# A change to a kernel

A Trainium2 kernel in Tile for eight cores. Each change is traced through the code before it is run; then its result is given, and at the end why.

## The inputs

From the reference program:

~~~python
D_MODEL = 1024
BATCH = 1
SEQ = 512
DEPTH = 2
CTX_LEN = 256
GRID_W = 64
HEAD_DIM = 64
N_HEADS_A = (D_MODEL // 2) // HEAD_DIM
N_KV_A = N_HEADS_A // 4
GQA_GROUP = N_HEADS_A // N_KV_A
WINDOW = 128
BLOCK = 128
BAND = BLOCK + 2 * WINDOW
CONV_CH = D_MODEL // 4
CONV_W = 3
DIFF_DIM = 32
N_HEADS_C = (D_MODEL // 4) // (2 * DIFF_DIM)
N_EXPERTS = 16
EXPERT_FF = D_MODEL
CAPACITY_FACTOR = 2
ROPE_THETA = 10000.0
EPS = 1e-6
NEG_INF = -1e30
A_Q = N_HEADS_A * HEAD_DIM
A_KV = N_KV_A * HEAD_DIM
C_QK = N_HEADS_C * 2 * DIFF_DIM
C_V = N_HEADS_C * 2 * DIFF_DIM
PROJ_SPLITS = (A_Q, A_KV, A_KV, CONV_CH, CONV_CH, CONV_CH, C_QK, C_QK, C_V)
PROJ_DIM = A_Q + 2 * A_KV + 3 * CONV_CH + 2 * C_QK + C_V
MIX_DIM = A_Q + CONV_CH + C_V
kernel_name = 'hybrid_parallel_heads_ec_moe_dit'
_drawn_inputs = setup_float32
def setup_float32(seed: int = 0) -> dict:
    key = jax.random.key(0)
    ks = jax.random.split(key, 20)
    D = D_MODEL
    f32 = jnp.float32
    def nrm(k, shape, s):
        return jax.random.normal(k, shape, f32) * s
    return {
        'x': nrm(ks[0], (BATCH, SEQ, D), 1.0),
        'c': nrm(ks[1], (BATCH, D), 1.0),
        'ctx': nrm(ks[2], (BATCH, CTX_LEN, D), 1.0),
        'c_ctx': nrm(ks[3], (D,), 1.0),
        'w_ada': nrm(ks[4], (DEPTH, D, 6 * D), 0.5 * D ** -0.5),
        'b_ada': nrm(ks[5], (DEPTH, 6 * D), 0.02),
        'norm1': 1.0 + nrm(ks[6], (DEPTH, D), 0.02),
        'norm2': 1.0 + nrm(ks[7], (DEPTH, D), 0.02),
        'w_in': nrm(ks[8], (DEPTH, D, PROJ_DIM), D ** -0.5),
        'w_out': nrm(ks[9], (DEPTH, MIX_DIM, D), MIX_DIM ** -0.5),
        'attn_sink': nrm(ks[10], (DEPTH, N_HEADS_A), 0.5),
        'conv_w': nrm(ks[11], (DEPTH, CONV_W, CONV_CH), CONV_W ** -0.5),
        'diff_lambda': nrm(ks[12], (DEPTH, 4, DIFF_DIM), 0.1),
        'diff_subln': 1.0 + nrm(ks[13], (DEPTH, 2 * DIFF_DIM), 0.02),
        'router': nrm(ks[14], (DEPTH, D, N_EXPERTS), D ** -0.5),
        'w_gate': nrm(ks[15], (DEPTH, N_EXPERTS, D, EXPERT_FF), D ** -0.5),
        'w_up': nrm(ks[16], (DEPTH, N_EXPERTS, D, EXPERT_FF), D ** -0.5),
        'w_down': nrm(ks[17], (DEPTH, N_EXPERTS, EXPERT_FF, D), EXPERT_FF ** -0.5),
        'norm_final': 1.0 + nrm(ks[18], (D,), 0.02),
    }
def setup_float32(seed=0):
    import zlib
    import numpy as np
    out = dict(_drawn_inputs(seed))
    spreads = {}
    factors = {'norm1': 5.367,
     'norm2': 6.235,
     'attn_sink': 8.0,
     'diff_subln': 190.915,
     'norm_final': 23.819,
     'diff_lambda': 2.739}
    for name, (base, spread) in spreads.items():
        noise = np.random.default_rng([zlib.crc32(name.encode()), seed]).standard_normal(out[name].shape)
        drawn = base * np.exp(spread * noise) if base else spread * noise
        out[name] = __import__('jax').numpy.asarray(drawn.astype(out[name].dtype))
    for name, factor in factors.items():
        out[name] = (out[name] * factor).astype(out[name].dtype)
    return out
def setup_inputs():
    return {k: jnp.asarray(v).astype(jnp.bfloat16) for k, v in setup_float32(0).items()}
~~~

## The kernel

This version passes the check below. Parts that the changes do not touch are left out, as marked.

~~~python
import math
from contextlib import ExitStack
import ml_dtypes
import numpy as np
import concourse.bass as bass
import concourse.tile as tile
from concourse import mybir
F32 = mybir.dt.float32
BF = mybir.dt.bfloat16
I32 = mybir.dt.int32
ALU = mybir.AluOpType
ACT = mybir.ActivationFunctionType
AX = mybir.AxisListType
G8 = [list(range(8))]
EPS = 1e-6
NEG = -1e30
AXES = ("core_a", "core_b", "hbm")
NPBF = ml_dtypes.bfloat16
DEPTH = 3
def input_shard_spec():
    return {
        "x": (None, AXES, None),
        "ctx": (None, AXES, None),
        "w_ada": (None, None, AXES),
        "b_ada": (None, AXES),
        "w_gate": (None, AXES, None, None),
        "w_up": (None, AXES, None, None),
        "w_down": (None, AXES, None, None),
    }
def _angles(n):
    inv = 10000.0 ** (-np.arange(0, n, 2, dtype=np.float32) / np.float32(n))
    t = np.arange(512)
    row = (t // 64).astype(np.float32)
    col = (t % 64).astype(np.float32)
    return row[:, None] * inv[None, :], col[:, None] * inv[None, :]
def _rope_tables(d):
# ... lines 37 to 45 left out
    swap = np.zeros((d, d), np.float32)
# ... lines 47 to 51 left out
    return np.tile(cos, (rep, 1)), np.tile(sin, (rep, 1)), np.kron(np.eye(rep, dtype=np.float32), swap)
def _constants():
# ... lines 54 to 65 left out
    iota = np.tile(np.arange(64, dtype=np.float32), (128, 1))
# ... lines 67 to 72 left out
    i2c = np.zeros((128, 64), np.float32)
# ... lines 74 to 81 left out
    selc = np.zeros((128, 14, 128), np.float32)
# ... lines 83 to 94 left out
    for be in range(12):
# ... lines 96 to 102 left out
        selc=selc.reshape(128, 14 * 128).astype(NPBF),
        sel36=sel36.astype(NPBF),
    )
def kernel(tc, ins, outs):
# ... lines 107 to 111 left out
    V, A, PE, mm = nc.vector, nc.scalar, nc.tensor, nc.tensor.matmul
    def bc(ap, shape):
        return ap.to_broadcast(shape)
    with ExitStack() as es:
        es.enter_context(tc.manual_schedule(engines={mybir.EngineType.SP}))
        wp = es.enter_context(tc.sbuf_pool(name="wp", bufs=1))
        sp = es.enter_context(tc.sbuf_pool(name="sp", bufs=1))
        st = es.enter_context(tc.sbuf_pool(name="st", bufs=1))
        psum = {"n": 0, "wide": False}
        def psum_layout(wide):
            if "stack" in psum:
                psum["stack"].close()
            psum["stack"] = ExitStack()
            psum["pool"] = psum["stack"].enter_context(tc.psum_pool(name=f"pp{psum['n']}", bufs=1))
            psum["n"] += 1
            psum["wide"] = wide
        psum_layout(False)
        es.callback(lambda: psum["stack"].close())
        def ps(name, dt=F32):
            return psum["pool"].tile(
                [128, 1024 if dt == F32 else 2048], dt, name=name, tag="ps", bufs=3 if psum["wide"] else 2
            )
        def pb(name, dt=F32):
            if psum["wide"] and name == "warm":
                return ps(name, dt)
            second = name.startswith("po") or name in ("psqA1", "psqx1", "psc", "plg", "pb2")
            tag, bufs = (("po" if second else "pt"), 1) if psum["wide"] else ("pb", 4)
            return psum["pool"].tile([128, 512 if dt == F32 else 1024], dt, name=name, tag=tag, bufs=bufs)
        def allgather(name, dst, src, pattern, kind="repeat", sizes=None):
            sizes = sizes or ({"a": 16} if "(b a)" in pattern else None)
            with tc.collective(replica_groups=G8, shared_outs=[dst], sems=1, stream=name) as cc:
                (s,) = cc.sems
                inc = cc.remote_dma_broadcast_einops(dst, src, remote_sem=s, **{kind: pattern}, sizes=sizes)
                return cc.wait_inc(s, inc, acquire=[dst])
        def pe_order():
            return tc.manual_schedule(engines={mybir.EngineType.PE})
        def warm(cnt, src=None):
            w = pb("warm")
            for _ in range(cnt):
                mm(w[:, 0:512], ident, trib[:] if src is None else src, start=True, stop=True)
        def nosync(later, earlier, why):
            tc.add_manual_dep(
                later.ins, earlier.ins.name,
                mybir.DependencyInfo(mybir.DependencyClass.NoSync, mybir.DependencyReason.DATA),
                reason=why,
            )
        def after(later, earlier, why):
            tc.add_manual_dep(
                later.ins, earlier.ins.name,
                mybir.DependencyInfo(mybir.DependencyClass.Sync, mybir.DependencyReason.DATA),
                reason=why,
            )
        chain, gates = [], {}
        def wload(o, i):
            d = nc.sync.dma_start(out=o, in_=i)
            if len(chain) >= DEPTH:
                after(d, chain[-DEPTH], "bounded weight stream")
            chain.append(d)
            return d
        def wt(name):
            return wp.tile([128, 4096], BF, name=name, tag="w", bufs=13)
# ... lines 173 to 185 left out
        def load_win(l, between=None):
            wi = ins["w_in"][l].rearrange("(k p) n -> p k n", p=128)
            def tl(nm):
                return wt(f"win{l}{nm}")[:].rearrange("p (k n) -> p k n", k=8)
            t = tl("kk")
# ... lines 191 to 243 left out
        bfc = sp.tile([128, 396], BF, name="bfc")
        nc.sync.dma_start(out=bfc[:], in_=cst["bfc"][:, :])
        ident, ones, i2, i2c, nkb = bfc[:, 0:128], bfc[:, 128:256], bfc[:, 256:320], bfc[:, 320:384], bfc[:, 384:396]
        crow = sp.tile([16, 128], BF, name="crow")
        nc.sync.dma_start(out=crow[0:8, :], in_=ins["c"][0].rearrange("(k p) -> k p", p=128))
        nc.sync.dma_start(out=crow[8:16, :], in_=ins["c_ctx"].rearrange("(k p) -> k p", p=128))
        brow = sp.tile([12, 128], BF, name="brow")
        nc.sync.dma_start(out=brow[:], in_=ins["b_ada"].rearrange("l (k p) -> (l k) p", p=128))
        xin = st.tile([96, 1024], BF, name="xin", tag="ht")
        nc.scalar.dma_start(out=xin[0:64, :], in_=ins["x"][0, :, :])
        nc.scalar.dma_start(out=xin[64:96, :], in_=ins["ctx"][0, :, :])
        LN, EXP = "natural_log_exp_and_others", "exp_and_others"
        A.preload_act_table_set(LN)
        ada = load_ada(0)
        vrow = sp.tile([54, 128], BF, name="vrow")
# ... lines 259 to 267 left out
        sinkb = sp.tile([128, 16], BF, name="sinkb")
        lamb = sp.tile([128, 256], BF, name="lamb")
        nc.gpsimd.dma_start(out=sinkb[:], in_=ins["attn_sink"].rearrange("l h -> (l h)").partition_broadcast(128))
        nc.gpsimd.dma_start(out=lamb[:], in_=ins["diff_lambda"].rearrange("l a d -> (l a d)").partition_broadcast(128))
        epsb = sp.tile([128, 1], F32, name="epsb")
        V.memset(epsb[:], EPS)
        f32c = sp.tile([128, 384 + 64 + 96], F32, name="f32c")
        swA, swC, bd = (f32c[:, i * 128:(i + 1) * 128] for i in range(3))
        iota, ind = f32c[:, 384:448], f32c[0:2, 448:544]
        selc = sp.tile([128, 14, 128], BF, name="selc")
        sel36 = sp.tile([36, 12], BF, name="sel36")
        rope = sp.tile([128, 4, 64], F32, name="rope")
        maskt = sp.tile([128, 512], BF, name="maskt")
        trib = sp.tile([128, 512], BF, name="trib")
        rout = sp.tile([128, 2, 8, 16], BF, name="rout")
        def load_consts():
            wload(f32c[:], cst["f32c"][:, :])
            wload(
                rope[:].rearrange("p a c -> p (a c)"),
                cst["rope"][bass.ds(pid, 1), :, :].rearrange("o p f -> (o p) f"),
            )
        def load_selc():
            wload(selc[:].rearrange("p a b -> p (a b)"), cst["selc"][:, :])
# ... lines 291 to 306 left out
        def rsqrt(v, n, scale, np_=128):
            y = st.tile([128, n], F32, name="rsy", tag="rsy", bufs=2)
            t = st.tile([128, n], F32, name="rst", tag="rst", bufs=2)
            ln = A.activation(t[0:np_], v, ACT.Ln, bias=epsb[0:np_], scale=scale)
            if table:
                nosync(ln, table[-1], "table")
            A.activation(y[0:np_], t[0:np_], ACT.Exp, scale=-0.5)
            return y[0:np_]
        HALVES, PARTS = ((0, 4), (4, 8)), ((0, 5), (5, 8))
        def square(sq, n, a, b):
            A.activation(sq[:, a:b, 0:n], xT[:, a:b, 0:n], ACT.Square)
        def new_sq():
            return st.tile([128, 8, 96], BF, name="sq", tag="sq")
        def stat(sq, n):
            pss = pb("pss")
            for k in range(8):
                mm(pss[:, 0:n], ones, sq[:, k, 0:n], start=(k == 0), stop=(k == 7))
            return rsqrt(pss[:, 0:n], n, 1.0 / 1024)
        def stat_rows(sq, n):
            pss = pb("psr")
            for k in range(8):
                mm(pss[0:n, 0:1], sq[:, k, 0:n], ones[:, 0:1], start=(k == 0), stop=(k == 7))
            return rms_rows(pss, n)
        def rms_rows(pss, n):
            return rsqrt(pss[0:n, 0:1], 1, 1.0 / 1024, n)
        def scale_feat(dst, src, a_, n, k0, k1, op=ALU.mult):
            for a, b, s in [s for s in segs_all if s[0] < n]:
                V.tensor_tensor(
                    dst[:, k0:k1, a:b], src[:, :, a:b], bc(a_[:, k0:k1, s:s + 1], [128, k1 - k0, b - a]), op
                )
        def new_split():
            return st.tile([128, 8, 96], BF, name="hh", tag="hh"), st.tile([128, 8, 96], BF, name="hl", tag="hl")
        def split(hh, hl, h, n, a, b):
            A.activation(hh[:, a:b, 0:n], h[:, a:b, 0:n], ACT.Copy)
            V.tensor_tensor(hl[:, a:b, 0:n], h[:, a:b, 0:n], hh[:, a:b, 0:n], ALU.subtract)
        def by_r(dst, src, r, a, b):
            V.tensor_tensor(dst[:, a:b], src[:, a:b], bc(r.unsqueeze(1), [128, b - a, 96]), ALU.mult)
        def norm_mod(md, first, sq):
# ... lines 345 to 347 left out
            else:
                h = st.tile([128, 8, 96], F32, name="h", tag="h")
# ... lines 350 to 361 left out
        def modulation_mm(l, ada):
            pm = pb(f"pm{l}")
            for k in range(8):
                for t in range(6):
                    mm(
                        pm[:, t * 4:t * 4 + 4], ada[k // 4][:, k % 4, t * 128:(t + 1) * 128],
                        sT[:, k].rearrange("p z s -> p (z s)"), start=(k == 0 and t == 0), stop=(k == 7 and t == 5),
                    )
            return pm
        def modulation(l, pm, between=None):
            pmv = pm[:, 0:24].rearrange("p (t z s) -> p t z s", z=2, s=2)
            mo = sp.tile([128, 6, 2], F32, name=f"mo{l}")
            V.tensor_tensor(mo[:], pmv[:, :, 0], bc(bT[:, l].unsqueeze(2), [128, 6, 2]), ALU.add)
            V.tensor_tensor(mo[:], mo[:], pmv[:, :, 1], ALU.add)
            md = sp.tile([128, 8, 12], F32, name=f"md{l}")
# ... lines 377 to 383 left out
            for i, nt in ((1, n1T), (4, n2T)):
                a = sp.tile([128, 8, 2], F32, name=f"modA{l}{i}")
# ... lines 386 to 392 left out
        def router_bias(l, md):
            bh = sp.tile([128, 2, 8, 2], BF, name=f"bh{l}")
            V.tensor_copy(bh[:, 0], md["B2"])
            V.tensor_tensor(bh[:, 1], md["B2"], bh[:, 0], ALU.subtract)
            p1 = pb("pb1")
            for k in range(8):
                for z in range(2):
                    mm(p1[0:2, 0:16], bh[:, z, k, :], rout[:, l, k, :], start=(k + z == 0), stop=(k + z == 8))
            bw = sp.tile([2, 16], F32, name=f"bw{l}")
            V.tensor_copy(bw[:], p1[0:2, 0:16])
            p2 = pb("pb2")
            mm(p2[0:96, 0:16], ind, bw[:], start=True, stop=True)
            lb = sp.tile([96, 16], F32, name=f"lb{l}")
            V.tensor_copy(lb[:], p2[0:96, 0:16])
            md["lb"] = lb
        with tc.manual_schedule(
            engines={mybir.EngineType.PE, mybir.EngineType.DVE, mybir.EngineType.Activation}
        ):
            xT = sp.tile([128, 8, 96], F32, name="xT")
# ... lines 412 to 420 left out
            cT = sp.tile([128, 16], F32, name="cT")
            V.tensor_copy(cT[:], pc0[:, 0:16])
            sg = sp.tile([128, 16], F32, name="sg")
# ... lines 424 to 427 left out
            sT = sp.tile([128, 8, 2, 2], BF, name="sT")
# ... lines 429 to 431 left out
            h0 = st.tile([128, 8, 96], F32, name="h", tag="h")
# ... lines 433 to 436 left out
            bT_ = sp.tile([128, 12], F32, name="bT")
# ... lines 438 to 442 left out
            vT = sp.tile([128, 54], F32, name="vT")
# ... lines 444 to 450 left out
        sinkx = sp.tile([128, 2, 4], BF, name="sinkx")
        sinkc = sp.tile([128, 2], BF, name="sinkc")
        rowf = sp.tile([128, 2], F32, name="rowf")
        rowfc = sp.tile([128, 1], F32, name="rowfc")
        def small_rows():
            skv = sinkb[:].rearrange("p (l i h) -> p l i h", l=2, h=2)
            V.tensor_copy(sinkx[0:64], skv[0:64, :, :, 0])
            V.tensor_copy(sinkx[64:128], skv[64:128, :, :, 1])
            skc = sinkb[:, 0:8].rearrange("p (g h) -> p g h", g=2)
            for i in range(4):
                V.tensor_copy(sinkc[32 * i:32 * i + 32], skc[32 * i:32 * i + 32, :, i])
            lm = sp.tile([128, 2, 2, 32], F32, name="lm")
            lbv = lamb[:].rearrange("p (l a b d) -> p l a b d", l=2, a=2, b=2)
            lams = sp.tile([128, 2, 2], F32, name="lams")
            for l in range(2):
                V.tensor_tensor(lm[:, l], lbv[:, l, :, 0, :], lbv[:, l, :, 1, :], ALU.mult)
            V.tensor_reduce(lams[:], lm[:], AX.X, ALU.add)
            A.activation(lams[:], lams[:], ACT.Exp)
            for l in range(2):
                li = 0.8 - 0.6 * math.exp(-0.3 * l)
                V.memset(rowf[0:64, l:l + 1], 1.0)
                V.tensor_tensor(rowf[64:128, l:l + 1], lams[64:128, l, 1:2], lams[64:128, l, 0:1], ALU.subtract)
                V.tensor_scalar(rowf[64:128, l:l + 1], rowf[64:128, l:l + 1], -li, None, ALU.add)
                if l == 0:
                    for i in range(4):
                        s = slice(32 * i, 32 * i + 32)
                        if i % 2 == 0:
                            V.memset(rowfc[s], 1.0)
                        else:
                            V.tensor_tensor(rowfc[s], lams[s, 0, 1:2], lams[s, 0, 0:1], ALU.subtract)
                            V.tensor_scalar(rowfc[s], rowfc[s], -li, None, ALU.add)
        hal = sp.tile([128, 10, 8], F32, name="hal")
        V.memset(hal[:], 0.0)
        SA, SC = 64 ** -0.5, 32 ** -0.5
        def layer(l, md, win, wout, moe, mid, sq1):
# ... lines 486 to 492 left out
            def proj(o, w, nt=96):
                for k in range(8):
                    mm(o[:, 0:nt], w[:, k], hh[:, k, 0:nt], start=(k == 0), stop=False)
                    mm(o[:, 0:nt], w[:, k], hl[:, k, 0:nt], start=False, stop=(k == 7))
            def rotate(x, pr, groups):
                rt = st.tile([128, 6, 64], F32, name="rt", tag="rt")
                pv = pr[:, 0:384].rearrange("p (a b) -> p a b", b=64)
                for a, b, c in groups:
                    V.tensor_tensor(rt[:, a:b], pv[:, a:b], bc(rope[:, c + 1:c + 2], [128, b - a, 64]), ALU.mult)
                    V.tensor_tensor(x[:, a:b, 0:64], x[:, a:b, 0:64], bc(rope[:, c:c + 1], [128, b - a, 64]), ALU.mult)
                a, b = groups[0][0], groups[-1][1]
                V.tensor_tensor(x[:, a:b, 0:64], x[:, a:b, 0:64], rt[:, a:b], ALU.add)
            def swap(pr, x, groups):
                for a, b, c in groups:
                    mm(pr[:, a * 64:b * 64], swC if c else swA, x[:, a:b, 0:64], start=True, stop=True)
            def halves_out(dst, src, w):
                A.activation(dst[:, 0:w], src[:, 0:w], ACT.Copy)
                V.tensor_copy(dst[:, w:2 * w], src[:, w:2 * w])
# ... lines 511 to 513 left out
            kf = st.tile([128, 3, 96], F32, name="kf", tag="kf")
            A.activation(kf[:].rearrange("p a b -> p (a b)"), pk[:, 0:288], ACT.Copy)
            pq = ps("pq")
            qf = st.tile([128, 6, 96], F32, name="qf", tag="ht")
# ... lines 518 to 531 left out
            k2 = st.tile([128, 2, 3, 96], BF, name="k2", tag="k2")
# ... lines 533 to 544 left out
            ks = st.tile([128, 6, 96], BF, name="ks", tag="ks")
            A.activation(ks[:, 0:3].rearrange("p a b -> p (a b)"), pks[0][:, 0:288], ACT.Copy)
            ks_done = V.tensor_copy(ks[:, 3:6].rearrange("p a b -> p (a b)"), pks[1][:, 0:288])
            kall = sp.tile([128, 8, 6, 96], BF, name=f"kall{l}", tag="big1")
# ... lines 549 to 552 left out
            vs = st.tile([96, 2, 384], BF, name="vs", tag="vs")
            after(A.activation(vs[:, 0], pvv[0:96, 0:384], ACT.Copy), ks_done, "keys first")
            V.tensor_tensor(vs[:, 1], pvv[0:96, 0:384], vs[:, 0], ALU.subtract)
            vall = sp.tile([128, 6, 2, 384], BF, name=f"vall{l}", tag="big2")
# ... lines 557 to 559 left out
            )
            after(gates[f"wout{l}"], vwait, "exchange first")
            qx = st.tile([128, 2, 6, 64], BF, name="qx", tag="qx")
            qc = st.tile([128, 2, 6, 32], BF, name="qc", tag="qc")
            def split_q(a, b):
                A.activation(qx[:, 0, a:b], qf[:, a:b, 0:64], ACT.Copy)
                V.tensor_tensor(qx[:, 1, a:b], qf[:, a:b, 0:64], qx[:, 0, a:b], ALU.subtract)
                if not last:
                    A.activation(qc[:, 0, a:b], qf[:, a:b, 64:96], ACT.Copy)
                    V.tensor_tensor(qc[:, 1, a:b], qf[:, a:b, 64:96], qc[:, 0, a:b], ALU.subtract)
            def cproj(i):
                o = i * 96 if i < 5 else 0
                proj(pcv[i // 5][:, o:o + 96], win[f"c{i}"], n)
# ... lines 573 to 579 left out
            for hd in range(4):
                for z in range(2):
                    for j in range(2):
                        o = (hd % 2) * 256 + z * 128 + j * 64
                        mm(psq[hd // 2][:, o:o + 64], selc[:, (hd % 2) * 2 + j], qx[:, z, 4 + hd // 2, :], start=True, stop=True)
            qsC = st.tile([128, 4, 2, 128], BF, name="qsC", tag="scr0")
            A.activation(qsC[:, 0:2].rearrange("p a b c -> p (a b c)"), psq[0][:, 0:512], ACT.Copy)
            V.tensor_copy(qsC[:, 2:4].rearrange("p a b c -> p (a b c)"), psq[1][:, 0:512])
            gb = st.tile([128, 2, 96], F32, name="gb", tag="gb")
            up = st.tile([128, 2, 100], F32, name="up", tag="up")
            cin = st.tile([128, 2, 96], F32, name="cin", tag="cin")
            hs = st.tile([128, 2, 4], F32, name="hs", tag="hs")
            if last:
                V.memset(up[:], 0.0)
                V.memset(hs[:], 0.0)
            A.activation(cin[:, :, 0:n], pcv[0][:, 0:192].rearrange("p (a b) -> p a b", a=2)[:, :, 0:n], ACT.Copy)
            A.activation(gb[:, :, 0:n], pcv[0][:, 192:384].rearrange("p (a b) -> p a b", a=2)[:, :, 0:n], ACT.Copy)
            for c, o in ((0, 384), (1, 0)):
                for a, b, d in ((0, 64, 1), (64, 96, 67)):
                    if a < n:
                        V.tensor_tensor(up[:, c, d:d + b - a], pcv[c][:, o + a:o + b], cin[:, c, a:b], ALU.mult)
            for i, j in ((0, 1), (1, 64), (2, 67), (3, 98)):
                if not last or i < 2:
                    V.tensor_copy(hs[:, :, i:i + 1], up[:, :, j:j + 1])
            allgather("hal", hal[:, 1:9, :], hs[:].rearrange("p c j -> p (c j)"), "R p f -> S p R f")
            for h in range(4):
                proj(pq[:, h * 96:h * 96 + 96], win[f"qA{h}"], n)
            A.activation(
                qf[:, 0:4, 0:n], pq[:, 0:384].rearrange("p (a b) -> p a b", a=4)[:, :, 0:n], ACT.Copy, scale=SA
            )
            qsA = st.tile([128, 4, 2, 128], BF, name="qsA", tag="scr1")
            if l == 0:
                with tc.issue_after(ks_done.ins):
                    small_rows()
            kv_ = kall[:].rearrange("p r t (b a) -> p t b r a", a=16)
            exps = []
            def softmax_rows(S, w, sink, rf):
                ww = w + 1 if sink else w
                nm = st.tile([128, 1], F32, name="nm", tag="nm", bufs=4)
                V.tensor_reduce(nm[:], S[:, 0:ww], AX.X, ALU.max, negate=True)
                P = st.tile([128, 776], BF, name="P", tag="P", bufs=3)
                sm = st.tile([128, 1], F32, name="sm", tag="sm", bufs=4)
                exps.append(A.activation(P[:, 0:ww], S[:, 0:ww], ACT.Exp, bias=nm[:], accum_out=sm[:]))
                V.reciprocal(sm[:], sm[:])
                if rf is None:
                    V.tensor_scalar(P[:, 0:w], P[:, 0:w], sm[:], None, ALU.mult)
                else:
                    V.tensor_scalar(P[:, 0:w], P[:, 0:w], sm[:], rf, ALU.mult, ALU.mult)
                return P
            def flip(P, w):
                pt = pb("pt", BF)
                for b in range(w // 128):
                    PE.transpose(pt[:, b * 128:(b + 1) * 128], P[:, b * 128:(b + 1) * 128], ident)
                PT = st.tile([128, 768], BF, name="PT", tag="PT", bufs=3)
                A.activation(PT[:, 0:w], pt[:, 0:w], ACT.Copy)
                return PT
            def flip_sum(P, w, i2_):
                pt = pb("pt")
                for b in range(w // 128):
                    mm(pt[:, b * 64:(b + 1) * 64], P[:, b * 128:(b + 1) * 128], i2_, start=True, stop=True)
                PT = st.tile([128, 768], BF, name="PT", tag="PT", bufs=3)
                A.activation(PT[:, 0:w // 2], pt[:, 0:w // 2], ACT.Copy)
                return PT
            VA = lambda b, z, g: vall[:, b, z, g * 64:(g + 1) * 64]
            VC = lambda b, z, h: vall[:, b, z, 128 + h * 64:128 + (h + 1) * 64]
            def pv_heads(dst, PT, pitch, c0, c1, lhs, b0, nbk):
                for i in range(nbk):
                    for z in range(2):
                        mm(
                            dst, lhs(b0 + i, z), PT[:, i * pitch + c0:i * pitch + c1],
                            start=(i == 0 and z == 0), stop=(i == nbk - 1 and z == 1),
                        )
            yh = st.tile([128, 8, 96], BF, name="yh", tag="yh")
            yl = st.tile([128, 8, 96], BF, name="yl", tag="yl")
            yT = st.tile([128, 2, 96], F32, name="yT", tag="yT")
            if not last:
                qsx = st.tile([128, 1024], BF, name="qsx", tag="vs")
                qsCc = qsx[:, 0:512].rearrange("p (h z m) -> p h z m", h=4, z=2)
                qsAc = qsx[:, 512:1024].rearrange("p (g z m) -> p g z m", g=2, z=2)
            def pair_queries():
                psq = pb("psqA0"), pb("psqA1")
                for i in range(4):
                    for z in range(2):
                        for hl_ in range(2):
                            o = (i % 2) * 256 + z * 128 + hl_ * 64
                            mm(psq[i // 2][:, o:o + 64], selc[:, 8 + hl_], qx[:, z, i, :], start=True, stop=True)
                A.activation(qsA[:, 0:2].rearrange("p a b c -> p (a b c)"), psq[0][:, 0:512], ACT.Copy)
                V.tensor_copy(qsA[:, 2:4].rearrange("p a b c -> p (a b c)"), psq[1][:, 0:512])
            def ctx_queries():
                psq = pb("psqx0"), pb("psqx1")
                for hd in range(4):
                    for z in range(2):
                        for j in range(2):
                            o = hd * 128 + z * 64 + j * 32
                            mm(psq[0][:, o:o + 32], selc[:, (hd % 2) * 2 + j], qc[:, z, 4 + hd // 2, :], start=True, stop=True)
                for g in range(2):
                    for z in range(2):
                        for q in range(4):
                            o = g * 256 + z * 128 + q * 32
                            mm(psq[1][:, o:o + 32], selc[:, 8 + q % 2], qc[:, z, 2 * g + q // 2, :], start=True, stop=True)
                A.activation(qsx[:, 0:512], psq[0][:, 0:512], ACT.Copy)
                V.tensor_copy(qsx[:, 512:1024], psq[1][:, 0:512])
            def tile_C(h):
                u, hp = h // 2, (h % 2) * 64
                def score():
                    S = ps("S")
                    for z in range(2):
                        mm(S[:, 0:512], qsC[:, h, z, :], kv_[:, 2 + h, 0:4], start=(z == 0), stop=(z == 1))
                    for z in range(2):
                        mm(S[:, 512:768], qsC[:, h, z, :], kv_[:, 2 + h, 4:6], start=(z == 0), stop=(z == 1))
                    return S
                def values(PT):
                    po = pb("poC")
                    pv_heads(po[hp:hp + 64, 0:64], PT, 64, 0, 64, lambda b, z: VC(b, z, h), 0, 6)
                    V.tensor_copy(yT[hp:hp + 64, u, 0:64], po[hp:hp + 64, 0:64])
                return (
                    score, lambda S: softmax_rows(S, 768, False, rowf[:, l:l + 1]),
                    lambda P: flip_sum(P, 768, i2), values,
                )
            def tile_Cc(u):
                def score():
                    S = ps("Sc")
                    for hl_ in range(2):
                        h = 2 * u + hl_
                        for z in range(2):
                            mm(
                                S[hl_ * 64:hl_ * 64 + 64, 0:256], qsCc[:, h, z, :], kv_[:, 2 + h, 4:6],
                                start=(z == 0), stop=(z == 1),
                            )
                    return S
                def values(PT):
                    po = pb("poCc")
                    for hl_ in range(2):
                        pv_heads(
                            po[hl_ * 64:hl_ * 64 + 64, 0:32], PT, 64, hl_ * 32, hl_ * 32 + 32,
                            lambda b, z: VC(b, z, 2 * u + hl_), 4, 2,
                        )
                    V.tensor_copy(yT[:, u, 64:96], po[:, 0:32])
                return (
                    score, lambda S: softmax_rows(S, 256, False, rowfc[:]), lambda P: flip_sum(P, 256, i2c), values,
                )
            def tile_A(i):
                g = i // 2
                def score():
                    S = ps("S")
                    for z in range(2):
                        mm(S[:, 0:512], qsA[:, i, z, :], kv_[:, g, 0:4], start=(z == 0), stop=False)
                    mm(S[:, 0:512], ident, maskt[:], start=False, stop=True)
                    for z in range(2):
                        mm(S[:, 512:768], qsA[:, i, z, :], kv_[:, g, 4:6], start=(z == 0), stop=(z == 1))
                    mm(S[:, 768:769], ident, sinkx[:, l, i:i + 1], start=True, stop=True)
                    return S
                def values(PT):
                    po = pb("poA")
                    for hl_ in range(2):
                        pv_heads(
                            po[hl_ * 64:hl_ * 64 + 64, 0:64], PT, 128, hl_ * 64, hl_ * 64 + 64,
                            lambda b, z: VA(b, z, g), 0, 6,
                        )
                    A.activation(yh[:, i, 0:64], po[:, 0:64], ACT.Copy)
                    V.tensor_tensor(yl[:, i, 0:64], po[:, 0:64], yh[:, i, 0:64], ALU.subtract)
                return score, lambda S: softmax_rows(S, 768, True, None), lambda P: flip(P, 768), values
            def tile_Ac(g):
                def score():
                    S = ps("Sc")
                    for z in range(2):
                        mm(S[:, 0:256], qsAc[:, g, z, :], kv_[:, g, 4:6], start=(z == 0), stop=(z == 1))
                    mm(S[:, 256:257], ident, sinkc[:, g:g + 1], start=True, stop=True)
                    return S
                def values(PT):
                    po = pb("poAc")
                    for q in range(4):
                        pv_heads(
                            po[(q % 2) * 64:(q % 2) * 64 + 64, (q // 2) * 32:(q // 2) * 32 + 32],
                            PT, 128, q * 32, q * 32 + 32, lambda b, z: VA(b, z, g), 4, 2,
                        )
                    pov = po[:, 0:64].rearrange("p (h t) -> p h t", h=2)
                    A.activation(yh[:, 2 * g:2 * g + 2, 64:96], pov, ACT.Copy)
                    V.tensor_tensor(yl[:, 2 * g:2 * g + 2, 64:96], pov, yh[:, 2 * g:2 * g + 2, 64:96], ALU.subtract)
                return score, lambda S: softmax_rows(S, 256, True, None), lambda P: flip(P, 256), values
            def diff_norm():
                sqc = st.tile([128, 2, 96], F32, name="sqc", tag="sqc")
                A.activation(sqc[:, :, 0:n], yT[:, :, 0:n], ACT.Square)
                psc = pb("psc")
                mm(psc[:, 0:2 * n], bd, sqc[:, :, 0:n], start=True, stop=True)
                rc = rsqrt(psc[:, 0:2 * n], 2 * n, 1.0 / 64)
                sl = st.tile([128, 1], F32, name="sl", tag="sl")
                V.tensor_scalar(sl[:], slT[:, l:l + 1], 1.0 - li, None, ALU.mult)
                V.scalar_tensor_tensor(
                    yT[:, :, 0:n], yT[:, :, 0:n], sl[:], rc.rearrange("p (c t) -> p c t", c=2), ALU.mult, ALU.mult
                )
                A.activation(yh[:, 6:8, 0:n], yT[:, :, 0:n], ACT.Copy)
                V.tensor_tensor(yl[:, 6:8, 0:n], yT[:, :, 0:n], yh[:, 6:8, 0:n], ALU.subtract)
            def conv_out():
                hv = hal[:].rearrange("p r (c j) -> p r c j", c=2)
# ... lines 775 to 779 left out
                yc = st.tile([128, 2, 98], F32, name="yc", tag="yc")
                yt = st.tile([128, 2, 98], F32, name="yt", tag="yt")
                for c in range(2):
                    nc.gpsimd.tensor_scalar(yc[:, c], up[:, c, 0:98], cvT[:, l, 0, c:c + 1], None, ALU.mult)
                    for j in (1, 2):
                        nc.gpsimd.tensor_scalar(yt[:, c], up[:, c, j:j + 98], cvT[:, l, j, c:c + 1], None, ALU.mult)
                        nc.gpsimd.tensor_tensor(yc[:, c], yc[:, c], yt[:, c], ALU.add)
                nc.gpsimd.tensor_tensor(gb[:, :, 0:64], yc[:, :, 0:64], gb[:, :, 0:64], ALU.mult)
                if not last:
                    nc.gpsimd.tensor_tensor(gb[:, :, 64:96], yc[:, :, 66:98], gb[:, :, 64:96], ALU.mult)
            def conv_done():
                nosync(A.activation(yh[:, 4:6, 0:n], gb[:, :, 0:n], ACT.Copy), exps[-1], "attention first")
                V.tensor_tensor(yl[:, 4:6, 0:n], gb[:, :, 0:n], yh[:, 4:6, 0:n], ALU.subtract)
            C, CC, AA, AC = tile_C, tile_Cc, tile_A, tile_Ac
            pox_ = []
            def out_mm(d, k, start, stop):
                if not pox_:
                    pox_.append(ps("pox"))
                w = wout[k][:, d * 128:(d + 1) * 128]
                o = pox_[0][:, d * 128:d * 128 + n]
                mm(o, w, yh[:, k, 0:n], start=start, stop=False)
                mm(o, w, yl[:, k, 0:n], start=False, stop=stop)
            def out_part(ks):
                for k in ks:
                    for d in range(8):
                        out_mm(d, k, k == 4 and d % 4 == 0, False)
            if last:
                order = [C(0), C(1), C(2), C(3), AA(0), AA(1), AA(2), AA(3)]
                hooks = {2: conv_out, 5: conv_done, 6: diff_norm}
            else:
                order = [C(0), C(1), C(2), C(3), AA(0), AC(0), AA(1), CC(0), AA(2), CC(1), AC(1), AA(3)]
                hooks = {2: conv_out, 8: conv_done, 11: diff_norm}
            psum_layout(True)
            T = len(order)
            Ss = {t: order[t][0]() for t in range(3)}
            prq = pb("prqA")
            swap(prq, qf, ((0, 4, 0),))
            rotate(qf, prq, ((0, 4, 0),))
            split_q(0, 4)
            Ps, PTs = {}, {}
            for t in range(T + 2):
                if t < T:
                    Ps[t] = order[t][1](Ss.pop(t))
                if 1 <= t <= T:
                    PTs[t - 1] = order[t - 1][2](Ps.pop(t - 1))
                if t >= 2:
                    order[t - 2][3](PTs.pop(t - 2))
                if t == 1:
                    pair_queries()
                if t + 3 < T:
                    Ss[t + 3] = order[t + 3][0]()
                if t == 1 and not last:
                    ctx_queries()
                if t in hooks:
                    hooks[t]()
                if t >= T - 1:
                    out_part(((4, 5), (0, 1), (6, 7))[t - T + 1])
            router_bias(l, md)
            pox = pox_[0]
            for a, b in HALVES:
                for k in (2, 3):
                    for d in range(a, b):
                        out_mm(d, k, False, k == 3 and d == b - 1)
            gt = st.tile([128, 8, 96], F32, name="gt", tag="h")
            xa = st.tile([128, 8, 96], F32, name="xa", tag="xa")
# ... lines 845 to 847 left out
            for a, b in HALVES:
# ... lines 849 to 854 left out
                for k in range(a, b):
                    mm(plg[0:n, 0:16], hh[:, k, 0:n], rout[:, l, k, :], start=(k == 0), stop=False)
                for k in range(a, b):
                    mm(pss[0:n, 0:1], sq[:, k, 0:n], ones[:, 0:1], start=(k == 0), stop=(k == 7))
                for k in range(a, b):
                    mm(plg[0:n, 0:16], hl[:, k, 0:n], rout[:, l, k, :], start=False, stop=(k == 7))
            r2 = rms_rows(pss, n)
            aff = st.tile([96, 16], F32, name="aff", tag="aff")
            V.scalar_tensor_tensor(aff[0:n], plg[0:n, 0:16], r2, md["lb"][0:n], ALU.mult, ALU.add)
            lgm = st.tile([96, 1], F32, name="lgm", tag="lgm")
            V.tensor_reduce(lgm[0:n], aff[0:n], AX.X, ALU.max, negate=True)
            lgs = st.tile([96, 1], F32, name="lgs", tag="lgs")
            A.activation(aff[0:n], aff[0:n], ACT.Exp, bias=lgm[0:n], accum_out=lgs[0:n])
            V.reciprocal(lgs[0:n], lgs[0:n])
            aff_done = V.tensor_scalar(aff[0:n], aff[0:n], lgs[0:n], None, ALU.mult)
            affc = sp.tile([128, nb, 2], F32, name=f"affc{l}")
# ... lines 871 to 874 left out
            ht = st.tile([96, 1024], BF, name="ht", tag="ht")
# ... lines 876 to 881 left out
            h2 = sp.tile([128, nb, 1024], BF, name=f"h2{l}", tag="big1")
            hwait = allgather("h2", h2[:], ht[0:n, :], "R (b a) c -> S (R a) b c")
            after(gates[f"h{l}"], hwait, "exchange first")
            psum_layout(False)
            apc = st.tile([128, 6, 2, 3], BF, name="apc", tag="apc")
            are = st.tile([128, 6, 2], F32, name="are", tag="are")
# ... lines 888 to 895 left out
            apT = st.tile([36, 128], BF, name="apT", tag="apT")
# ... lines 897 to 907 left out
            ohx = st.tile([128, 4, 2, 64], BF, name="ohx", tag="ohx")
            ohc = st.tile([128, 2, 2, 32], BF, name="ohc", tag="ohc")
            blocks = ((0, 4),) if last else ((0, 4), (4, 2))
            def rank_of(e):
                rk = st.tile([128, 6], F32, name="rk", tag="rk", bufs=2)
                for b0, nbk in blocks:
# ... lines 914 to 916 left out
                    scr = st.tile(
# ... lines 918 to 939 left out
            def gather(e):
                xs = st.tile([128, 8, 96], BF, name="xs", tag=("xa", "qx")[e])
# ... lines 942 to 968 left out
            acts = [st.tile([128, 8, 96], BF, name="act", tag="P", bufs=3) for _ in range(2)]
            def gate_up(e, xs, fh):
# ... lines 971 to 981 left out
                th = st.tile([128, 4, 96], F32, name="th", tag="PT", bufs=3)
# ... lines 983 to 989 left out
            YX = st.tile([128, 1024], BF, name="YX", tag="ht")
            YC = st.tile([64, 1024], BF, name="YC", tag="vs")
            def down_both():
                for dh in range(2):
                    py = ps("py")
                    for f in range(8):
                        for e in range(2):
                            mm(
                                py[64 * e:64 * e + 64, 0:512], acts[e][:, f, 0:64],
                                moe["w_down", e, f // 4][:, f % 4, dh * 512:(dh + 1) * 512],
                                start=(f == 0), stop=(f == 7),
                            )
                    A.activation(YX[:, dh * 512:dh * 512 + 256], py[:, 0:256], ACT.Copy)
                    V.tensor_copy(YX[:, dh * 512 + 256:dh * 512 + 512], py[:, 256:512])
            def down(e):
                for dh in range(2):
                    py = ps("py")
# ... lines 1007 to 1032 left out
            gx = st.tile([128, 2], F32, name="gx", tag="gx")
# ... lines 1034 to 1044 left out
            WX = st.tile([128, 512], BF, name="WX", tag="WX")
            V.tensor_scalar(WX[:], pw[:, 0:512], gx[:, 0:1], None, ALU.mult)
            if not last:
# ... lines 1048 to 1050 left out
                WC = st.tile([64, 256], BF, name="WC", tag="WC")
# ... lines 1052 to 1063 left out
            for hf, (a, b) in enumerate(PARTS):
                psd = sp.tile([128, 8, b - a, n], BF, name=f"psd{l}{hf}", tag=("big2", "psd1")[hf])
# ... lines 1066 to 1085 left out
                prc = sp.tile([128, 8, (b - a) * n], BF, name=f"prc{l}{hf}", tag=("big1", "prc1")[hf])
# ... lines 1087 to 1090 left out
            if not last:
                after(gates["comb0"], cwait, "exchange first")
            warm(8)
            pac = ps("pac")
# ... lines 1095 to 1112 left out
        for nm, part in ((None, slice(0, 3)), ("wout1", slice(3, 9)), ("h1", slice(9, 12))):
# ... lines 1114 to 1117 left out
        def prefetch():
            nxt["md"] = modulation(1, modulation_mm(1, ada1))
        sq1 = layer(0, md0, win, wout, moe, prefetch, None)
        sqf = layer(1, nxt["md"], win1, wout1, moe1, lambda: None, sq1)
        t = st.tile([128, 8, 96], F32, name="ft", tag="h")
# ... lines 1123 to 1131 left out
        fo = st.tile([64, 1024], BF, name="fo", tag="ht")
# ... lines 1133 to 1140 left out
~~~

## The check

Each version is built for the chip and then run in the instruction-level simulator with its race detector on. The run must end, and the outputs must be finite and agree with the reference within bounds. A version can fail by a data race, a semaphore race, a deadlock, NaN or inf, wrong values, a read of memory that it has not written, or a refusal by the build. The simulator fills memory that was never written with NaN and refuses most reads of bytes that still belong to an earlier tile. Tile gives a tile its slot at its first write; tiles of one tag take their slots in the order in which the code first writes them, while other ready work may be reordered; a deadlock over slots is found when the kernel is built.

## Change 1, to the kernel above

~~~diff
--- before.py
+++ after.py
@@ -612,14 +612,15 @@
                 with tc.issue_after(ks_done.ins):
                     small_rows()
             kv_ = kall[:].rearrange("p r t (b a) -> p t b r a", a=16)
-            exps = []
-            def softmax_rows(S, w, sink, rf):
+            def soft_exp(S, w, sink):
                 ww = w + 1 if sink else w
                 nm = st.tile([128, 1], F32, name="nm", tag="nm", bufs=4)
                 V.tensor_reduce(nm[:], S[:, 0:ww], AX.X, ALU.max, negate=True)
                 P = st.tile([128, 776], BF, name="P", tag="P", bufs=3)
                 sm = st.tile([128, 1], F32, name="sm", tag="sm", bufs=4)
-                exps.append(A.activation(P[:, 0:ww], S[:, 0:ww], ACT.Exp, bias=nm[:], accum_out=sm[:]))
+                A.activation(P[:, 0:ww], S[:, 0:ww], ACT.Exp, bias=nm[:], accum_out=sm[:])
+                return P, sm
+            def soft_scale(P, sm, w, rf):
                 V.reciprocal(sm[:], sm[:])
                 if rf is None:
                     V.tensor_scalar(P[:, 0:w], P[:, 0:w], sm[:], None, ALU.mult)
@@ -665,20 +666,22 @@
                             mm(psq[i // 2][:, o:o + 64], selc[:, 8 + hl_], qx[:, z, i, :], start=True, stop=True)
                 A.activation(qsA[:, 0:2].rearrange("p a b c -> p (a b c)"), psq[0][:, 0:512], ACT.Copy)
                 V.tensor_copy(qsA[:, 2:4].rearrange("p a b c -> p (a b c)"), psq[1][:, 0:512])
-            def ctx_queries():
-                psq = pb("psqx0"), pb("psqx1")
+            def ctx_queries_C():
+                psq = pb("psqx0")
                 for hd in range(4):
                     for z in range(2):
                         for j in range(2):
                             o = hd * 128 + z * 64 + j * 32
-                            mm(psq[0][:, o:o + 32], selc[:, (hd % 2) * 2 + j], qc[:, z, 4 + hd // 2, :], start=True, stop=True)
+                            mm(psq[:, o:o + 32], selc[:, (hd % 2) * 2 + j], qc[:, z, 4 + hd // 2, :], start=True, stop=True)
+                A.activation(qsx[:, 0:512], psq[:, 0:512], ACT.Copy)
+            def ctx_queries_A():
+                psq = pb("psqx1")
                 for g in range(2):
                     for z in range(2):
                         for q in range(4):
                             o = g * 256 + z * 128 + q * 32
-                            mm(psq[1][:, o:o + 32], selc[:, 8 + q % 2], qc[:, z, 2 * g + q // 2, :], start=True, stop=True)
-                A.activation(qsx[:, 0:512], psq[0][:, 0:512], ACT.Copy)
-                V.tensor_copy(qsx[:, 512:1024], psq[1][:, 0:512])
+                            mm(psq[:, o:o + 32], selc[:, 8 + q % 2], qc[:, z, 2 * g + q // 2, :], start=True, stop=True)
+                A.activation(qsx[:, 512:1024], psq[:, 0:512], ACT.Copy)
             def tile_C(h):
                 u, hp = h // 2, (h % 2) * 64
                 def score():
@@ -693,7 +696,7 @@
                     pv_heads(po[hp:hp + 64, 0:64], PT, 64, 0, 64, lambda b, z: VC(b, z, h), 0, 6)
                     V.tensor_copy(yT[hp:hp + 64, u, 0:64], po[hp:hp + 64, 0:64])
                 return (
-                    score, lambda S: softmax_rows(S, 768, False, rowf[:, l:l + 1]),
+                    score, lambda S: soft_exp(S, 768, False), lambda P, sm: soft_scale(P, sm, 768, rowf[:, l:l + 1]),
                     lambda P: flip_sum(P, 768, i2), values,
                 )
             def tile_Cc(u):
@@ -716,7 +719,7 @@
                         )
                     V.tensor_copy(yT[:, u, 64:96], po[:, 0:32])
                 return (
-                    score, lambda S: softmax_rows(S, 256, False, rowfc[:]), lambda P: flip_sum(P, 256, i2c), values,
+                    score, lambda S: soft_exp(S, 256, False), lambda P, sm: soft_scale(P, sm, 256, rowfc[:]), lambda P: flip_sum(P, 256, i2c), values,
                 )
             def tile_A(i):
                 g = i // 2
@@ -738,7 +741,7 @@
                         )
                     A.activation(yh[:, i, 0:64], po[:, 0:64], ACT.Copy)
                     V.tensor_tensor(yl[:, i, 0:64], po[:, 0:64], yh[:, i, 0:64], ALU.subtract)
-                return score, lambda S: softmax_rows(S, 768, True, None), lambda P: flip(P, 768), values
+                return score, lambda S: soft_exp(S, 768, True), lambda P, sm: soft_scale(P, sm, 768, None), lambda P: flip(P, 768), values
             def tile_Ac(g):
                 def score():
                     S = ps("Sc")
@@ -756,13 +759,16 @@
                     pov = po[:, 0:64].rearrange("p (h t) -> p h t", h=2)
                     A.activation(yh[:, 2 * g:2 * g + 2, 64:96], pov, ACT.Copy)
                     V.tensor_tensor(yl[:, 2 * g:2 * g + 2, 64:96], pov, yh[:, 2 * g:2 * g + 2, 64:96], ALU.subtract)
-                return score, lambda S: softmax_rows(S, 256, True, None), lambda P: flip(P, 256), values
+                return score, lambda S: soft_exp(S, 256, True), lambda P, sm: soft_scale(P, sm, 256, None), lambda P: flip(P, 256), values
+            staged = []
             def diff_norm():
                 sqc = st.tile([128, 2, 96], F32, name="sqc", tag="sqc")
                 A.activation(sqc[:, :, 0:n], yT[:, :, 0:n], ACT.Square)
                 psc = pb("psc")
                 mm(psc[:, 0:2 * n], bd, sqc[:, :, 0:n], start=True, stop=True)
-                rc = rsqrt(psc[:, 0:2 * n], 2 * n, 1.0 / 64)
+                staged.append(psc)
+            def diff_scale():
+                rc = rsqrt(staged[0][:, 0:2 * n], 2 * n, 1.0 / 64)
                 sl = st.tile([128, 1], F32, name="sl", tag="sl")
                 V.tensor_scalar(sl[:], slT[:, l:l + 1], 1.0 - li, None, ALU.mult)
                 V.scalar_tensor_tensor(
@@ -788,7 +794,7 @@
                 if not last:
                     nc.gpsimd.tensor_tensor(gb[:, :, 64:96], yc[:, :, 66:98], gb[:, :, 64:96], ALU.mult)
             def conv_done():
-                nosync(A.activation(yh[:, 4:6, 0:n], gb[:, :, 0:n], ACT.Copy), exps[-1], "attention first")
+                A.activation(yh[:, 4:6, 0:n], gb[:, :, 0:n], ACT.Copy)
                 V.tensor_tensor(yl[:, 4:6, 0:n], gb[:, :, 0:n], yh[:, 4:6, 0:n], ALU.subtract)
             C, CC, AA, AC = tile_C, tile_Cc, tile_A, tile_Ac
             pox_ = []
@@ -803,37 +809,43 @@
                 for k in ks:
                     for d in range(8):
                         out_mm(d, k, k == 4 and d % 4 == 0, False)
+            def rope_A():
+                prq = pb("prqA")
+                swap(prq, qf, ((0, 4, 0),))
+                rotate(qf, prq, ((0, 4, 0),))
+                split_q(0, 4)
             if last:
                 order = [C(0), C(1), C(2), C(3), AA(0), AA(1), AA(2), AA(3)]
-                hooks = {2: conv_out, 5: conv_done, 6: diff_norm}
+                before = {0: [rope_A], 1: [pair_queries]}
+                hooks = {0: [conv_out], 4: [conv_done], 5: [diff_norm], 6: [diff_scale]}
+                parts = {6: (4, 5), 7: (0, 6), 8: (7, 1)}
             else:
-                order = [C(0), C(1), C(2), C(3), AA(0), AC(0), AA(1), CC(0), AA(2), CC(1), AC(1), AA(3)]
-                hooks = {2: conv_out, 8: conv_done, 11: diff_norm}
+                order = [C(0), C(1), C(2), C(3), CC(0), CC(1), AA(0), AC(0), AA(1), AC(1), AA(2), AA(3)]
+                before = {0: [ctx_queries_C, rope_A], 2: [pair_queries, ctx_queries_A]}
+                hooks = {0: [conv_out], 7: [conv_done, diff_norm], 8: [diff_scale]}
+                parts = {9: (4, 5), 10: (6, 7), 11: (0, 1)}
             psum_layout(True)
-            T = len(order)
-            Ss = {t: order[t][0]() for t in range(3)}
-            prq = pb("prqA")
-            swap(prq, qf, ((0, 4, 0),))
-            rotate(qf, prq, ((0, 4, 0),))
-            split_q(0, 4)
-            Ps, PTs = {}, {}
-            for t in range(T + 2):
-                if t < T:
-                    Ps[t] = order[t][1](Ss.pop(t))
-                if 1 <= t <= T:
-                    PTs[t - 1] = order[t - 1][2](Ps.pop(t - 1))
-                if t >= 2:
-                    order[t - 2][3](PTs.pop(t - 2))
-                if t == 1:
-                    pair_queries()
-                if t + 3 < T:
-                    Ss[t + 3] = order[t + 3][0]()
-                if t == 1 and not last:
-                    ctx_queries()
-                if t in hooks:
-                    hooks[t]()
-                if t >= T - 1:
-                    out_part(((4, 5), (0, 1), (6, 7))[t - T + 1])
+            with tc.manual_schedule(engines={mybir.EngineType.DVE, mybir.EngineType.Activation}):
+                T = len(order)
+                Ss = {t: order[t][0]() for t in range(3)}
+                Es, Ps, PTs = {0: order[0][1](Ss[0])}, {}, {}
+                for t in range(T + 2):
+                    if t + 1 < T:
+                        Es[t + 1] = order[t + 1][1](Ss.pop(t + 1))
+                    if t < T:
+                        Ps[t] = order[t][2](*Es.pop(t))
+                    if 1 <= t <= T:
+                        PTs[t - 1] = order[t - 1][3](Ps.pop(t - 1))
+                    if t >= 2:
+                        order[t - 2][4](PTs.pop(t - 2))
+                    for f in before.get(t, ()):
+                        f()
+                    if t + 3 < T:
+                        Ss[t + 3] = order[t + 3][0]()
+                    for f in hooks.get(t, ()):
+                        f()
+                    if t in parts:
+                        out_part(parts[t])
             router_bias(l, md)
             pox = pox_[0]
             for a, b in HALVES:
~~~

### Trace

1. The hunks, in order.
 - `softmax_rows` becomes `soft_exp` (tags "nm", "P", "sm") and `soft_scale`; list `exps` goes.
 - `ctx_queries` becomes `ctx_queries_C` (`psqx0`, first half of `qsx`) and `ctx_queries_A` (`psqx1`, second half of `qsx`, copied by `A` where `V` copied before).
 - The four tile functions return five entries.
 - `diff_norm` stops after the matmul into `psc` and keeps it in `staged`; `diff_scale` does the rest.
 - `conv_done` loses its `nosync` on `exps[-1]`.
 - `rope_A` wraps the rope of the query heads. `before` and `parts` are new, and so are the contents of `hooks` and, in layer 0, of `order`.
 - The pipeline loop runs one exp ahead, under `tc.manual_schedule(engines={DVE, Activation})`.

2. PSUM pools after `psum_layout(True)`. `ps` has tag "ps" with bufs=3, each tile 1024 fp32 = 2 banks, so 6 banks. `pb` gives tag "pt" or "po", each with bufs=1 and one bank. The total is 8 banks, which is full. Tag "po" takes names starting with "po" and also `psqA1`, `psqx1`, `psc`, `plg`, `pb2`. Everything else from `pb` shares the one "pt" slot.

3. Softmax split. Is `sm` read before it is written? `accum_out=sm[:]` writes it in `soft_exp`, and `V.reciprocal(sm[:], sm[:])` follows one trip later through `Es.pop(t)`, unpacked as `(P, sm)`. Slots: `P` of tile t+1 is first written in trip t, and the third-last `P`, tile t-2, was read by its flip in trip t-1. Three bufs suffice. `sm` has four, and tile t-3 was last read in trip t-1 or earlier. `nm` is consumed by the exp that follows it. No fault here.

4. Scores in "ps". S0, S1 and S2 fill three slots. `Es[0]` reads S0 before the loop; it stays in the dict, which adds no access. At t=0, S1 is read by exp, then S3 is written into the slot of S0. At t=4, S7 follows S4, whose exp was emitted at t=3. `pox` in the last layer is first written at t=6, after the exps of S6 and S7 at t=5 and t=6. In layer 0 it comes at t=9, where S9 was read at t=8. A slot is available each time.

5. Are the queries written before the scores that read them?
 - Layer 0: `ctx_queries_C` at t=0 writes `qsx[:, 0:512]`; CC(0) is tile 4, scored at t=1. It reads `qc[:, z, 4 + hd // 2, :]`, entries 4 and 5; their `split_q` call lies in lines 573 to 579, left out.
 - `rope_A` at t=0 writes entries 0 to 3 of `qx` and `qc`. `pair_queries` and `ctx_queries_A` run at t=2; AA(0), tile 6, is scored at t=3 and AC(0) at t=4.
 - Last layer: `pair_queries` at t=1 is listed before `Ss[4]`, which is AA(0). `qsx` does not exist there, and `before` calls no function that uses it.
 Each of these reads has an earlier writer.

6. Moved `A.activation(qsx[:, 512:1024], psq[:, 0:512], ACT.Copy)`: 128 partitions, PSUM fp32 to SBUF bf16. The PSUM page of the Trainium skill lets ScalarE read PSUM, so the operand is legal.

7. "pt" by hand in layer 0. At t=0 `psqx0` is written, copied by `A`, and then `prqA` takes the slot; `rotate` on `V` reads it. At t=1 `flip_sum` of tile 0 writes `pt`, copied by `A` inside the same call. At t=2 the order is flip of tile 1, then `psqA0`, copied inside `pair_queries`. Every occupant of "pt" is read to the end inside the function that writes it. The one slot keeps turning.

8. "po" by hand in layer 0. Values of tile 0 at t=2 write `poC`, read by `V.tensor_copy`. Then `psqA1`, read by `V.tensor_copy`, then `psqx1`, read by `A`. Trips 3 to 7 write one "po" tile each in `values`, read there. At t=7 the hooks are `[conv_done, diff_norm]`: values of tile 5 (`poCc`) come first and complete `yT`, then `diff_norm` writes `psc`. The function ends with `staged.append(psc)`. Does anything else take "po" before `psc` is read?

9. Trip t=8 in layer 0. The code emits, in this order: exp of tile 9, scale of tile 8, flip of tile 7, then `order[6][4](PTs.pop(6))`. Tile 6 is AA(0), so `values` does `po = pb("poA")`, tag "po", one slot. Only afterwards does the hook loop call `diff_scale`, whose `rsqrt(staged[0][:, 0:2 * n], ...)` contains the only reader of `psc`: `A.activation(t[0:np_], v, ACT.Ln, ...)`.

10. Can the scheduler lift the Ln above the work on `poA`? The whole loop lies in `manual_schedule` for DVE and Activation, which fixes the code order on those engines. On Activation the order at t=8 is: exp of tile 9, copy of PT 7, `A.activation(yh[:, i, 0:64], po[:, 0:64], ACT.Copy)` with i=0, and then Ln of `psc`. The waits are:
 - first matmul into `poA` waits for the "po" slot, held by `psc`;
 - `psc` is released after its accessors, the last of which is the Ln;
 - the Ln stands on Activation behind the `yh` copy;
 - the `yh` copy needs the finished `poA`.
 That is a closed cycle. `poA` cannot go before `psc` either, because tiles of one tag are first written in code order, and no second "po" slot exists.

11. The last layer repeats it: `diff_norm` at t=5 writes `psc` after values of C(3). At t=6 values of tile 4, AA(0), want "po" before the hook `diff_scale`. The same `yh` copy on Activation blocks the same Ln. In the version before the change Ln followed the matmul inside `diff_norm`, so `psc` was never open across a `values` call.

12. Remaining places. `out_part` begins with k=4 in both layers, so the starts at d=0 and d=4 clear each bank of `pox` first. Last layer: k=0 at t=7 has values of tile 4 from t=6; k=6 and 7 follow `diff_scale`; k=1 at t=8 has values of tile 5 from t=7. Layer 0: k=6, 7 at t=10 follow t=8; k=0 and k=1 at t=11 have AA(0), AC(0) and AA(1) from t=8 to t=10. With k=2, 3 left to the later loop, every k occurs once. `conv_done` reads `gb` after `conv_out`, whose first lines are left out; the printed gpsimd lines write `gb` earlier.

13. Weighing. The values and the order of first writes hold up; the slot cycle of step 10 is met on every schedule that keeps code order on Activation, and layer 0 meets it first. Since slots are assigned at build, the build is expected to report a deadlock over the "po" slot between `psc` and `poA`.

Verdict before the run: it deadlocks (chance of passing: 4 in 100).

### Result

The version deadlocked.

~~~text
concourse.bass_interp.DeadlockException: Deadlock detected!
Tile h20_1634 (needed by I-1636, InstRemoteDMABroadcastHostgenTriggerAnt from kernel.py::142) is waiting for a slot of tag 'big1' of pool 'sp' (bufs=1); all of that tag's slots are held by kall0_574.
Tile poA_1190 (needed by I-1191, InstMatmult from kernel.py::649) is waiting for a slot of tag 'po' of pool 'pp1' (bufs=1); all of that tag's slots are held by psc_1176.
If the tiles on a line above must be live at the same time, raise bufs= for their tag or give some of them another tag.
Core 0, ins I-205, InstDMACopy from kernel.py::166 deadlocked waiting for instruction I-1639, InstRemoteWaitInc from kernel.py::145 to complete in instruction I-205
Core 0, ins I-206, InstDMACopy from kernel.py::166 deadlocked waiting for instruction I-205, InstDMACopy from kernel.py::166 to start in instruction I-206
Core 0, ins I-208, InstDMACopy from kernel.py::166 deadlocked waiting for instruction I-206, InstDMACopy from kernel.py::166 to start in instruction I-208
Core 0, ins I-345, InstDMACopy from kernel.py::166 deadlocked waiting for instruction I-208, InstDMACopy from concourse/ke
~~~

## Trying a fix

Steps 8 to 10 found this fault: `poA_1190` (I-1191) waits for the one "po" slot of pp1, held by `psc_1176`. The h20_1634/kall0_574 and DMA lines follow from it; the message is cut. `psc` needs a slot that no `values` call wants.

~~~diff
--- before.py
+++ after.py
@@ -765,5 +765,5 @@
                 sqc = st.tile([128, 2, 96], F32, name="sqc", tag="sqc")
                 A.activation(sqc[:, :, 0:n], yT[:, :, 0:n], ACT.Square)
-                psc = pb("psc")
+                psc = ps("psc")
                 mm(psc[:, 0:2 * n], bd, sqc[:, :, 0:n], start=True, stop=True)
                 staged.append(psc)
~~~

With `psc` under "ps", `poA` no longer waits for the Ln. In layer 0 `psc` follows S10 and takes the slot of S8, read in trip 7; S11 takes that of S9, read first in trip 8; `pox` comes after `diff_scale`. In the last layer only S7 is still unread at `psc`. Three slots suffice and PSUM stays at 8 banks. The risk left is a second fault hidden by the deadlock, likely around left-out lines. Chance of passing: 80 in 100.

The patched version passed the check.

The pass confirms that three "ps" slots hold the scores, `psc` and then `pox` in both layers; the patched version was not run on a chip. The patch cures the cycle and keeps the split. It gives up one "ps" slot between `diff_norm` and `diff_scale`. The name "psc" in the tuple of `pb` is now unused. Another place, which was not tried, is `diff_norm` itself, taking the `rsqrt` back at the cost of part of the split.

## Why change 1 failed

The rule that decides the case stands under "The check": tiles of one tag are first written in code order. With one slot, the next tile's first write therefore waits for the last reader of the tile before it, and that reader must not depend on the next tile, whether through data or, as here, through the fixed order of its engine. Before the change `diff_norm` emitted the matmul and the Ln together, with no other "po" tile between them.

On a chip. The build stops while the instructions are being ordered, so no program exists and nothing reaches a chip.

The trace in hindsight. Steps 8 to 10 decided it, and the message names the same tiles, slot and holder. One sentence of step 2 is false: in the wide layout `pb` sends the name "warm" to `ps`, so not everything else shares the "pt" slot; the cycle does not rest on it. The failing run settles layer 0 only. The matching cycle in the last layer (step 11) is likely but was not shown, since the message names no tile of that layer; the patch covers both layers, for they share `diff_norm`. The `h20_1634` wait on 'big1' was not foreseen in the trace; it likely follows from the stalled attention, and the patched version passed with the "big1" lines unchanged. Step 5 rested on left-out lines for `split_q` of entries 4 and 5, and step 12 for the start of `conv_out`; the patched version, which keeps those calls unchanged, raises no fault there in the simulator.

To carry over. When a function that fills and reads a tile of a one-slot tag is split in two, list every first write to that tag between the halves, and check whether the delayed reader depends on the next tile, through data or by standing, on a manually ordered engine, behind work that needs it.
